# Two-layer hybrid trunk of HGRN, GLA, SSD and retention mixers

A Trainium2 kernel in Tile, and a series of changes to it. Each change is traced through the code, then its result is given.

Each layer projects the normalised input to four HGRN heads, two GLA pairs, two SSD groups and four retention heads, and adds the output projection of every pair of 128-row blocks into `xs`. Projections and output projections are generators in the deque `ready`; a mixer runs through `run`, and at each of its yields `fill` steps the front of `ready`, and now and then `spare[0]`, until that many nanoseconds are used up. Projection matmuls on TensorE use operands split into `hi` and `lo` parts and sum in the four `pp` banks, while mixers use the `sc`, `ms` and `po` banks; ScalarE and VectorE evacuate PSUM, and GpSimd helps to combine. Tile sets all semaphores and gives out the slots of `b4`, `b2`, `yh`, `yl`, `hi`, `lo` and `raw`, so the order in which the generators write their instructions decides whether every slot comes free.

## The inputs

The reference program's inputs, by name, type and shape:

~~~text
x: float32 [1, 1024, 1024]
c: float32 [1, 1024]
w_ada: float32 [2, 1024, 3072]
b_ada: float32 [2, 3072]
norm_g: float32 [2, 1024]
w_in: float32 [2, 1024, 7192]
hgrn_lb_logits: float32 [2, 512]
hgrn_onorm_g: float32 [2, 512]
ret_onorm_g: float32 [2, 512]
ssm_conv_w: float32 [2, 4, 1024]
ssm_conv_b: float32 [2, 1024]
ssm_dt_bias: float32 [2, 8]
ssm_a_log: float32 [2, 8]
ssm_d: float32 [2, 8]
ssm_norm_g: float32 [2, 512]
gla_w_gk2: float32 [2, 16, 256]
gla_b_gk2: float32 [2, 256]
gla_onorm_g: float32 [2, 512]
w_out: float32 [2, 2048, 1024]
final_g: float32 [1024]
~~~

## The kernel

This version passes the check below. Parts that the changes do not touch are left out, as marked.

~~~python
from collections import deque
from contextlib import ExitStack
import numpy as np
import concourse.bacc as bacc
import concourse.bass as bass
import concourse.tile as tile
from concourse import mybir
from concourse.bass_utils import run_bass_kernel_spmd
F32 = mybir.dt.float32
F32R = mybir.dt.float32r
I32 = mybir.dt.int32
U8 = mybir.dt.uint8
BF16 = mybir.dt.bfloat16
AF = mybir.ActivationFunctionType
ALU = mybir.AluOpType
MUL, ADD, SUB = ALU.mult, ALU.add, ALU.subtract
PSUM = bass.MemoryType.PSUM
P = 128
D = 1024
KT = D // P
L = 1024
NT = L // P
DEPTH = 2
EPS = 1e-6
C = 128
NC = L // C
RSQRT_SEED = 0x5F3759DF
LEVELS = (1, 2, 4, 8, 16)
AQ, AFG, AI, AG = 0, 512, 1024, 1536
RQ, RK, RV, RG = 2048, 2560, 3072, 3584
MZ, MX, MDT = 4096, 4608, 5632
GQ, GK, GV, GG, GLR = 5640, 5896, 6152, 6664, 7176
NDL = 24
F_UNITS, T_UNITS = {}, {}
F_COLS, T_COLS = [], []
def _f(name, col):
    F_UNITS[name] = len(F_COLS)
    F_COLS.append(col)
def _t(name, c0, c1):
    T_UNITS[name] = len(T_COLS)
    T_COLS.append((c0, c1))
# ... lines 42 to 59 left out
COLS, NCOLS = {}, 0
def _col(name, n):
    global NCOLS
    COLS[name] = (NCOLS, n)
    NCOLS += n
# ... lines 65 to 74 left out
ROWS, NROWS = {}, 0
def _row(name, n):
    global NROWS
    ROWS[name] = (NROWS, n)
    NROWS += n
# ... lines 80 to 85 left out
CST, NCST = {}, 0
def _cst(name, n):
    global NCST
    CST[name] = (NCST, n)
    NCST += n
# ... lines 91 to 99 left out
    def put(name, a):
        o, n = CST[name]
        out[:, o : o + n] = np.asarray(a).reshape(P, n)
# ... lines 103 to 117 left out
def level_masks():
    r = np.arange(P) % 32
    parts = [np.broadcast_to((r[:, None] == np.arange(32)[None, :])[:, None, :], (P, NC, 32))]
    for h in LEVELS:
        u = np.arange(16)
        t = (u // h) * 2 * h + h + u % h
        ok = (r[:, None] // (2 * h) == t[None, :] // (2 * h)) & (r[:, None] % (2 * h) < h)
        parts.append(np.broadcast_to(ok[:, None, :], (P, NC, 16)))
    return np.ascontiguousarray(np.concatenate([p.reshape(P, -1) for p in parts], axis=1).astype(np.float32))
def hybrid_trunk(ctx, nc, tc, t_in, out, gamma_c):
    vec, act, gp, pe = nc.vector, nc.scalar, nc.gpsimd, nc.tensor
    SL = 512
    cst = ctx.enter_context(tc.tile_pool(name="cst", bufs=1))
    wp = ctx.enter_context(tc.tile_pool(name="wp", bufs=4))
    big = ctx.enter_context(tc.tile_pool(name="big", bufs=11))
    mid = ctx.enter_context(tc.tile_pool(name="mid", bufs=5))
    yp = ctx.enter_context(tc.tile_pool(name="yp", bufs=4))
    sml = ctx.enter_context(tc.tile_pool(name="sml", bufs=4))
    pp = ctx.enter_context(tc.tile_pool(name="pp", bufs=4, space=PSUM))
    pm = ctx.enter_context(tc.tile_pool(name="pm", bufs=1, space=PSUM))
    seq = [0]
    def nm(s):
        seq[0] += 1
        return f"{s}_{seq[0]}"
    def big_t():
        return big.tile([P, 1024], F32, tag="b4", name=nm("b4"))
    def mid_t(n=512):
        return mid.tile([P, 512], F32, tag="b2", name=nm("b2"))[:, :n]
    def sm_t(tag, n, bufs=4, w=None):
        return sml.tile([P, w or n], F32, tag=tag, bufs=bufs, name=nm(tag))[:, :n]
    def ps_proj():
        return pp.tile([P, 512], F32, tag="pp", name=nm("pp"))
    def ps_mix(tag, bufs=1):
        return pm.tile([P, 512], F32, tag=tag, bufs=bufs, name=nm(tag))
    ready, spare, since = deque(), deque(), [0]
    def fill(ns):
        while ns > 0 and ready:
            try:
                d = next(ready[0])
            except StopIteration:
                ready.popleft()
                continue
            ns -= d
            since[0] += d
            if spare and since[0] >= 2500:
                since[0] = 0
                next(spare[0], None)
    def drain(*gens):
        while any(g in ready for g in gens):
            fill(1)
    def add(gen):
        ready.append(gen)
        return gen
    def run(mix):
        for ns in mix:
            fill(ns)
    cs = cst.tile([P, NCST], F32, name="cs")
    nc.scalar.dma_start(cs, t_in["cst"])
    cols = cst.tile([P, NCOLS], F32, name="cols")
    nc.sync.dma_start(cols, t_in["cols"])
    mk = cst.tile([P, 2 * (NC * 32 + 5 * NC * 16)], U8, name="mk")
    def k_(name, sub=None):
        o, n = CST[name]
        return cs[:, o : o + n]
    def col(name, j=None):
        o, n = COLS[name]
        return cols[:, o : o + n] if j is None else cols[:, o + j : o + j + 1]
    ident, upper, ones = k_("ident"), k_("upper"), k_("ones")
    after_r = cst.tile([P, P], F32R, name="after_r")
    vec.tensor_tensor(after_r, ones, upper, SUB)
    after = after_r.bitcast(F32)
    xs = cst.tile([P, NT, D], F32, name="xs")
    hh = [cst.tile([P, KT, 512], F32R, name=f"hh{i}") for i in range(2)]
    hl = [cst.tile([P, KT, 512], F32R, name=f"hl{i}") for i in range(2)]
    gate_b = cst.tile([P, D], F32, name="gate_b")
    ATs = [cst.tile([P, NC, C], F32, name=f"at{i}") for i in range(2)]
    Ds = cst.tile([P, 2 * NC * 32], F32, name="dg")
    gp.memset(Ds, 0.0)
    for i in range(2):
        gp.memset(ATs[i], 0.0)
    mhalf = cst.tile([P, 8], F32, name="mhalf")
    gp.memset(mhalf, -0.5)
    def rsqrt_of(ss, n, scale, eps):
        t = sm_t("rt", n, w=8)
        gp.tensor_scalar(t, ss, scale, eps, MUL, ADD)
        r = sm_t("ry", n, w=8)
        gp.tensor_tensor(r, t, mhalf[:, 0:n], ALU.pow)
        return r
    def bc(ap, shape):
        return ap.to_broadcast(shape)
    c_act = cst.tile([P, KT], F32, name="c_act")
    act.activation(c_act, col("c"), AF.Silu)
    gs = [cst.tile([P, KT], F32, name=f"gs{i}") for i in range(DEPTH)]
    sh = [cst.tile([P, KT], F32, name=f"sh{i}") for i in range(DEPTH)]
    def ada_sum(l, c0, n, out_):
        acc = big_t()[:, :n]
        out_.append(acc)
        for k in range(KT):
            for c in range(0, n, 512):
                w = wp.tile([P, 512], F32, tag="wa", bufs=1, name=nm("wa"))
                nc.sync.dma_start(w, t_in["w_ada"][l, k * P : (k + 1) * P, c0 + c : c0 + c + 512])
                ada_step(acc[:, c : c + 512], w, k)
                yield
    def ada_step(acc, w, k):
        if k == 0:
            vec.tensor_scalar(acc, w, c_act[:, 0:1], None, MUL)
        else:
            vec.scalar_tensor_tensor(acc, w, c_act[:, k : k + 1], acc, MUL, ADD)
    def columns_of(acc):
        n = acc.shape[1] // P
        ps = ps_mix("sc", 2)
        for j in range(n):
            pe.matmul(ps[:, j : j + 1], acc[:, j * P : (j + 1) * P], ones[:, 0:1], start=True, stop=True)
        return ps[:, 0:n]
    def set_shift(l, sums, k0=0):
        k = slice(k0, k0 + sums.shape[1])
        vec.tensor_tensor(sh[l][:, k], sums, col(("bsh", l))[:, k], ADD)
    def set_scale(l, sums, k0=0):
        k = slice(k0, k0 + sums.shape[1])
        vec.tensor_tensor(gs[l][:, k], sums, col(("bsc", l))[:, k], ADD)
        vec.scalar_tensor_tensor(gs[l][:, k], gs[l][:, k], 1.0, col(("ng", l))[:, k], ADD, MUL)
    def set_gate(l, acc):
        o, n = ROWS[("bg", l)]
        for i in range(2):
            s = slice(i * 512, i * 512 + 512)
            bgr = mid_t()
            nc.sync.dma_start(bgr, t_in["rows"][:, o + i * 512 : o + i * 512 + 512].partition_broadcast(P))
            ps = ps_mix("sc", 2)
            pe.matmul(ps, ones, acc[:, s], start=True, stop=True)
            vec.tensor_tensor(gate_b[:, s], ps, bgr, ADD)
    lb1 = cst.tile([P, 4], F32, name="lb1")
    om1 = cst.tile([P, 4], F32, name="om1")
# ... lines 250 to 262 left out
    def sum_squares(m, ss):
        junk = mid.tile([P, 1024], BF16, tag="b2", name=nm("junk"))
        act.activation(junk, xs[:, m, :], AF.Square, accum_out=ss)
    def squares(ms):
        ss = sm_t("ss", len(ms), w=8)
        for i, m in enumerate(ms):
            sum_squares(m, ss[:, i : i + 1])
        return ss
    def over_rms(ms, ss, engs=(gp,)):
        r = rsqrt_of(ss, len(ms), 1.0 / D, EPS)
        out_ = []
# ... lines 274 to 305 left out
    def split(raw, n, eng=vec):
        hi = wp.tile([P, SL], F32R, tag="hi", name=nm("whi"))[:, :n]
        lo = wp.tile([P, SL], F32R, tag="lo", name=nm("wlo"))[:, :n]
        act.copy(hi, raw)
        eng.tensor_tensor(lo, raw, hi.bitcast(F32), SUB)
        return hi, lo
    def raw_t(n):
        return wp.tile([P, SL], F32, tag="raw", bufs=2, name=nm("raw"))[:, :n]
    def load_f(l, name, s, eng=vec):
        raw = raw_t(512)
        nc.sync.dma_start(raw, t_in["wf"][l, F_UNITS[name]][:, s * 512 : (s + 1) * 512])
        return split(raw, 512, eng)
    def step_f(w, ps, half, k):
        hi, lo = w
        j = (k % 4) * P
        pe.matmul(ps, hi[:, j : j + P], hh[half][:, k, :], start=(k == 0), stop=False)
        pe.matmul(ps, lo[:, j : j + P], hh[half][:, k, :], start=False, stop=False)
        pe.matmul(ps, hi[:, j : j + P], hl[half][:, k, :], start=False, stop=(k == KT - 1))
    def proj_f(l, name, evac):
        pss = [ps_proj(), ps_proj()]
        for k in range(KT):
            if k % 4 == 0:
                w = load_f(l, name, k // 4)
            for half in range(2):
                step_f(w, pss[half], half, k)
                if k == KT - 1:
                    evac(half, pss[half])
                yield 640
    def first_f(l, names, evacs, order, mods, w, known=(KT, KT), first={}, made=0):
        pss = [[ps_proj(), ps_proj()] for _ in names]
        for n, (half, k) in enumerate(order):
# ... lines 337 to 341 left out
            for i, name in enumerate(names):
                if (i, k // 4) not in w:
                    w[(i, k // 4)] = load_f(l, name, k // 4)
                step_f(w[(i, k // 4)], pss[i][half], half, k)
                if k == KT - 1:
                    evacs[i](half, pss[i][half])
    def proj_t(l, name, evac):
        src = t_in["wt"][l, T_UNITS[name]]
        pss = [ps_proj() for _ in range(4)]
        for s in range(4):
            raw = raw_t(512)
            nc.sync.dma_start(raw, src[:, s * 512 : (s + 1) * 512])
            hi, lo = split(raw, 512)
            for k in (2 * s, 2 * s + 1):
                j = (k % 2) * 256
                for m in range(NT):
                    o = pss[m // 2][:, (m % 2) * 256 : (m % 2) * 256 + 256]
                    hhi = hh[m // 4][:, k, (m % 4) * P : (m % 4) * P + P]
                    hlo = hl[m // 4][:, k, (m % 4) * P : (m % 4) * P + P]
                    pe.matmul(o, hhi, hi[:, j : j + 256], start=(k == 0 and m % 2 == 0), stop=False,
                              skip_group_check=True)
                    pe.matmul(o, hhi, lo[:, j : j + 256], start=False, stop=False, skip_group_check=True)
                    pe.matmul(o, hlo, hi[:, j : j + 256], start=False, stop=(k == KT - 1), skip_group_check=True)
                    if k == KT - 1 and m % 2:
                        evac(m // 2, pss[m // 2].rearrange("p (m c) -> p m c", m=2))
                    yield 320
    def proj_pair(l, names, evac):
        src = t_in["wt"][l]
        for half in range(2):
            pss = [ps_proj() for _ in range(4)]
            for k in range(KT):
                raw = raw_t(512)
                for i, name in enumerate(names):
                    nc.sync.dma_start(raw[:, i * 256 : i * 256 + 256],
                                      src[T_UNITS[name]][:, k * 256 : k * 256 + 256])
                hi, lo = split(raw, 512)
                for m in range(4):
                    hhi = hh[half][:, k, m * P : m * P + P]
                    hlo = hl[half][:, k, m * P : m * P + P]
                    pe.matmul(pss[m], hhi, hi, start=(k == 0), stop=False)
                    pe.matmul(pss[m], hhi, lo, start=False, stop=False)
                    pe.matmul(pss[m], hlo, hi, start=False, stop=(k == KT - 1))
                    if k == KT - 1:
                        evac(4 * half + m, pss[m])
                    yield 690
    def proj_t_wide(l, name, evac, extra):
        src = t_in["wt"][l, T_UNITS[name]].rearrange("p (k c) -> p k c", k=KT)
        sx = t_in["wdl"][l].rearrange("p (k c) -> p k c", k=KT)
        W = 256 + NDL
        sl = []
        for k0 in (0, 3, 6):
            n = min(3, KT - k0)
            raw = big_t()[:, : n * W]
            r3 = raw.rearrange("p (k c) -> p k c", k=n)
            nc.sync.dma_start(r3[:, :, 0:256], src[:, k0 : k0 + n, :])
            nc.sync.dma_start(r3[:, :, 256:W], sx[:, k0 : k0 + n, :])
            hi = big.tile([P, 1024], F32R, tag="b4", name=nm("whi"))[:, : n * W]
            lo = big.tile([P, 1024], F32R, tag="b4", name=nm("wlo"))[:, : n * W]
            act.copy(hi, raw)
            vec.tensor_tensor(lo, raw, hi.bitcast(F32), SUB)
            sl.append((hi, lo))
        yield 0
        for half in range(2):
            pss = [ps_proj() for _ in range(4)]
            for k in range(KT):
                hi, lo = sl[k // 3]
                j = (k % 3) * W
                for q in range(4):
                    o = pss[q][:, :W]
                    hhi = hh[half][:, k, q * P : (q + 1) * P]
                    hlo = hl[half][:, k, q * P : (q + 1) * P]
                    pe.matmul(o, hhi, hi[:, j : j + W], start=(k == 0), stop=False)
                    pe.matmul(o, hhi, lo[:, j : j + W], start=False, stop=False)
                    pe.matmul(o, hlo, hi[:, j : j + W], start=False, stop=(k == KT - 1))
                    if k == KT - 1:
                        evac(half * 4 + q, pss[q][:, 0:256])
                        extra(half * 4 + q, pss[q][:, 256:W])
                    yield 350
    yT = {}
    outs, live = deque(), [0]
    def to_feature_major(l, y, kt, half, apart=False):
# ... lines 423 to 430 left out
        if apart:
            b = big.tile([P, 1024], F32R, tag="b4", name=nm("y"))
            hi, lo = b[:, 0:512], b[:, 512:1024]
        else:
            hi = yp.tile([P, 512], F32R, tag="yh", name=nm("yh"))
            lo = yp.tile([P, 512], F32R, tag="yl", name=nm("yl"))
# ... lines 437 to 440 left out
    def head_norm_gate(po, gt, half, eps):
        ss = sm_t("ss", 4, w=8)
        for c in range(4):
            junk = sml.tile([P, 256], BF16, tag="junk", bufs=1, name=nm("junk"))[:, :P]
            act.activation(junk, po[:, c, :], AF.Square, accum_out=ss[:, c : c + 1])
        r = rsqrt_of(ss, 4, 1.0 / P, eps)
        y = mid_t().rearrange("p (c v) -> p c v", c=4)
        for c in range(4):
            vec.scalar_tensor_tensor(y[:, c, :], po[:, c, :], r[:, c : c + 1], gt[:, half * 4 + c, :], MUL, MUL)
        return y
    def vector_scores(Q, Kt, f, nh, tiles, Dg, decay):
        seg = Q[0].shape[2]
        def q_at(s0, n):
            return Q[s0 // seg][:, :, s0 % seg : s0 % seg + n]
        def split2(a, h):
            return a.rearrange("p e (b two h) -> p e b two h", two=2, h=h)
# ... lines 457 to 466 left out
        T = f
# ... lines 468 to 471 left out
        for li, h in enumerate((1, 2, 4, 8, 16, 32, 64)):
# ... lines 473 to 514 left out
            T = Tn
# ... lines 516 to 539 left out
    def keys_token_major(Kt, half, ke):
        ps = ps_mix("sc", 2)
        for i in range(4):
            c = half * 4 + i
            pe.transpose(ps[:, i * P : (i + 1) * P], Kt[:, c * C : (c + 1) * C], ident)
        act.copy(ke, ps.rearrange("p (c d) -> p c d", c=4))
    def scan(l, kt, AT, q_at, ke_at, v, gt, decay, eps, apart=False, between=None):
        S = None
        y = [None, None]
        for half in range(2):
# ... lines 550 to 560 left out
            for i, c in enumerate(cs_):
                if S is not None:
                    pe.matmul(po[:, i, :], q_at(c), S, start=False, stop=True, skip_group_check=True)
                if c < NC - 1:
# ... lines 565 to 569 left out
                    S = Sn
# ... lines 571 to 582 left out
        def ev_q(half, ps):
            if half == 0:
                u["Q"] = big_t()
            q = u["Q"][:, half * 512 : half * 512 + 512]
            if h > 0:
                act.activation(q, ps, AF.Silu)
            else:
                act.activation(q, ps, AF.Sigmoid)
                vec.tensor_tensor(q, q, ps, MUL)
        def ev_f(half, ps):
            if half == 0:
                u["f"], u["K"] = big_t(), big_t()
            s = slice(half * 512, half * 512 + 512)
            act.activation(u["f"][:, s], ps, AF.Sigmoid)
            act.activation(u["K"][:, s], ps, AF.Sigmoid, scale=-1.0)
            if l > 0:
                vec.tensor_scalar(u["f"][:, s], u["f"][:, s], om1[:, h : h + 1], lb1[:, h : h + 1], MUL, ADD)
                vec.tensor_scalar(u["K"][:, s], u["K"][:, s], om1[:, h : h + 1], None, MUL)
        return [("aq", h), ("af", h)], [ev_q, ev_f]
    def hgrn_vg_wide(l, h, u, dl):
        def ev(m, ps):
            if m == 0:
                u["v"], u["g"] = vg_tiles()
            act.copy(u["v"][:, m, :], ps[:, 0:128])
            act.activation(u["g"][:, m, :], ps[:, 128:256], AF.Silu)
        yield from proj_t_wide(l, ("a", h), ev, lambda m, ps: act.copy(dl[:, m, :], ps))
    def hgrn_proj(l, h, u):
        for name, ev in zip(*hgrn_f(l, h, u)):
            yield from proj_f(l, name, ev)
        yield from vg_proj(l, ("a", h), u)
    def vg_tiles():
        return (big_t().rearrange("p (m c) -> p m c", m=NT), big_t().rearrange("p (m c) -> p m c", m=NT))
    def vg_proj(l, name, u):
        def ev(j, ps):
            if j == 0:
                u["v"], u["g"] = vg_tiles()
            vec.tensor_copy(u["v"][:, 2 * j : 2 * j + 2, :], ps[:, :, 0:128])
            act.activation(u["g"][:, 2 * j : 2 * j + 2, :], ps[:, :, 128:256], AF.Silu)
        yield from proj_t(l, name, ev)
    def hgrn_scores(l, h, u):
        u["T"] = []
        yield from vector_scores([u["Q"].unsqueeze(1)], u["K"], u["f"], 1, [ATs[h % 2]],
                                 Ds[:, (h % 2) * NC * 32 : (h % 2 + 1) * NC * 32], u["T"])
    def hgrn_scan(l, h, u):
        AT, Q, Kt, T = ATs[h % 2], u["Q"], u["K"], u["T"]
        ke = [mid_t().rearrange("p (c d) -> p c d", c=4) for _ in range(2)]
        for half in range(2):
            keys_token_major(Kt, half, ke[half])
        yield 200
        yield from scan(l, h, AT, lambda c: Q[:, c * C : (c + 1) * C], lambda c: ke[c // 4][:, c % 4, :],
                        u["v"], u["g"], lambda c: T[0][:, c : c + 1], EPS)
# ... lines 634 to 666 left out
    def gla_qk(l, p, u):
        def ev_q(half, ps):
            if half == 0:
                u["Q"] = [big_t().rearrange("p (e t) -> p e t", e=2) for _ in range(2)]
                for q in u["Q"]:
                    gp.memset(q[64:128, 0, :], 0.0)
                    gp.memset(q[0:64, 1, :], 0.0)
            act.copy(u["Q"][half][0:64, 0, :], ps[0:64, :])
            act.copy(u["Q"][half][64:128, 1, :], ps[64:128, :])
        def ev_k(half, ps):
            if half == 0:
                u["K"] = big_t()
            act.copy(u["K"][:, half * 512 : half * 512 + 512], ps)
        yield from proj_f(l, ("gq", p), ev_q)
        yield from proj_f(l, ("gk", p), ev_k)
    def gla_scores(l, u):
        u["T"] = []
        yield from vector_scores(u["Q"], u["K"], u["f"], 2, ATs, Ds, u["T"])
        ke = u["ke"] = big_t().rearrange("p (c d) -> p c d", c=NC)
        for half in range(2):
            keys_token_major(u["K"], half, ke[:, half * 4 : half * 4 + 4, :])
        yield 200
    def gla_scan(l, p, e, u, w):
        yield from scan(l, 12 + 2 * p + e, ATs[e], lambda c: u["Q"][c // 4][:, e, (c % 4) * C : (c % 4 + 1) * C],
                        lambda c: u["ke"][:, c, :], w["v"], w["g"], lambda c: u["T"][0][:, c : c + 1], 64.0 * EPS)
    def ret_tables():
        rt = big_t()
        nc.sync.dma_start(rt, t_in["rot"])
        return (rt[:, 0:512].rearrange("p (m d) -> p m d", m=NT), rt[:, 512:1024].rearrange("p (m d) -> p m d", m=NT))
    def ret_proj(l, h, tables, u):
        if not tables:
            tables.extend(ret_tables())
        def ev(m, ps):
            if m == 0:
                u["q"], u["k"] = vg_tiles()
                u["v"], u["g"] = vg_tiles()
            act.copy(u["q"][:, m, :], ps[:, 0:128])
            vec.tensor_copy(u["k"][:, m, :], ps[:, 128:256])
            vec.tensor_copy(u["v"][:, m, :], ps[:, 256:384])
            act.activation(u["g"][:, m, :], ps[:, 384:512], AF.Silu)
            if m % 4 == 3:
                ms_ = slice(m - 3, m + 1)
                for qk in ("q", "k"):
                    x = u[qk][:, ms_, :].rearrange("p m (e d) -> p m e d", e=2)
                    t = mid_t().rearrange("p (m e d) -> p m e d", m=4, e=2)
                    for dst, by in ((t, tables[1]), (x, tables[0])):
                        vec.tensor_tensor(dst, x, bc(by[:, ms_, :].unsqueeze(2), [P, 4, 2, 64]), MUL)
                    gp.tensor_tensor(x[:, :, 0, :], x[:, :, 0, :], t[:, :, 1, :], SUB)
                    gp.tensor_tensor(x[:, :, 1, :], x[:, :, 1, :], t[:, :, 0, :], ADD)
        yield from proj_pair(l, (("rqk", h), ("rvg", h)), ev)
    def ret_mix(l, h, u, between=None):
        AT = ATs[h % 2]
        QT, KTt = big_t(), big_t()
        for half in range(2):
            for src, dst, tag in ((u["q"], QT, "sc"), (u["k"], KTt, ("ms", "po")[half])):
                ps = ps_mix(tag, 2 if tag == "sc" else 1)
                for i in range(4):
                    pe.transpose(ps[:, i * P : (i + 1) * P], src[:, half * 4 + i, :], ident)
                act.copy(dst[:, half * 512 : half * 512 + 512], ps)
            yield 1500
        o, _ = CST["rke"]
        vec.tensor_scalar(u["k"], u["k"], cs[:, o + h : o + h + 1], None, MUL)
        ke = u["k"]
        o, _ = CST["rmask"]
        rm = cs[:, o + h * P : o + (h + 1) * P]
        oe, _ = CST["reps"]
        for half in range(2):
            ps = ps_mix("sc", 2)
            for i in range(4):
                c = half * 4 + i
                pe.matmul(ps[:, i * P : (i + 1) * P], KTt[:, c * C : (c + 1) * C], QT[:, c * C : (c + 1) * C],
                          start=True, stop=True)
            vec.tensor_tensor(AT[:, half * 4 : half * 4 + 4, :], ps.rearrange("p (c t) -> p c t", c=4),
                              bc(rm.unsqueeze(1), [P, 4, P]), MUL)
            yield 200
        yield 600
        yield from scan(l, 4 + h, AT, lambda c: QT[:, c * C : (c + 1) * C], lambda c: ke[:, c, :], u["v"], u["g"],
                        lambda c: gamma_c[h], cs[:, oe + h : oe + h + 1], h >= 2, between)
    def ssd_steps(l, dl, st):
        def rowb(name, n):
            t = sm_t("rb" + str(name[0]), n, bufs=1)
            o, _ = ROWS[name]
            nc.sync.dma_start(t, t_in["rows"][:, o : o + n].partition_broadcast(P))
            return t
        def t64(tag):
            return sm_t(tag, 64, bufs=1)
        dtb, al, dsk = rowb(("dtb", l), 8), rowb(("alog", l), 8), rowb(("dsk", l), 8)
        act.activation(al, al, AF.Exp)
        tmp = mid_t()
        v, e, q, r = (tmp[:, 64 * i : 64 * i + 64] for i in range(4))
        v3 = v.rearrange("p (c h) -> p c h", c=NC)
        vec.tensor_tensor(v3, dl[:, :, 0:8], bc(dtb.unsqueeze(1), [P, NC, 8]), ADD)
        vec.scalar_tensor_tensor(e, v, -1.0, v, MUL, ALU.max)
        act.activation(e, e, AF.Exp, scale=-1.0)
        vec.tensor_scalar(q, e, 2.0, None, ADD)
        vec.reciprocal(q, q)
        vec.tensor_tensor(e, e, q, MUL)
        vec.tensor_tensor(q, e, e, MUL)
        vec.tensor_scalar(r, q, 2.0 / 17.0, 2.0 / 15.0, MUL, ADD)
        for n in (13, 11, 9, 7, 5, 3, 1):
            vec.tensor_tensor(r, r, q, MUL)
            vec.tensor_scalar(r, r, 2.0 / n, None, ADD)
        vec.tensor_tensor(r, r, e, MUL)
        dt = t64("dt")
        vec.scalar_tensor_tensor(dt, v, 0.0, r, ALU.max, ADD)
        la = tmp[:, 256:320]
        vec.scalar_tensor_tensor(la.rearrange("p (c h) -> p c h", c=NC), dt.rearrange("p (c h) -> p c h", c=NC), -1.0,
                                 bc(al.unsqueeze(1), [P, NC, 8]), MUL, MUL)
        yield 12000
        ps = ps_mix("ms")
        pe.matmul(ps[:, 0:64], upper, la, start=True, stop=True)
        pe.matmul(ps[:, 64:128], after, la, start=True, stop=True)
        pe.matmul(ps[:, 128:192], ones, la, start=True, stop=True)
        ex = sm_t("dx", 192, bufs=1)
        act.activation(ex, ps[:, 0:192], AF.Exp)
        lah = sml.tile([P, 64], F32R, tag="lah", bufs=1, name=nm("lah"))
        vec.tensor_copy(lah, la)
        lal = t64("lal")
        vec.tensor_tensor(lal, la, lah.bitcast(F32), SUB)
        w = t64("dw")
        vec.tensor_tensor(w, ex[:, 64:128], dt, MUL)
        def v3_(a):
            return a.rearrange("p (c h) -> p c h", c=NC)
        st.update(dt=v3_(dt), la=(v3_(lah.bitcast(F32)), v3_(lal)), ec=v3_(ex[:, 0:64]), w=v3_(w),
                  dec=v3_(ex[:, 128:192]), dsk=dsk)
    def conv(l, ch, u, name):
        o, _ = COLS[("cw", l)]
        w = [cols[:, o + ch * 4 + j : o + ch * 4 + j + 1] for j in range(4)]
        t = []
        def ev(half, ps):
            if half == 0:
                t.append(big_t())
                u[name] = big_t()
            raw, acc = t[0], u[name]
            s = slice(half * 512, half * 512 + 512)
            act.copy(raw[:, s], ps)
            act.activation(acc[:, s], ps, AF.Identity, bias=col(("cb", l), ch), scale=w[3])
            if half == 1:
                for d in (1, 2, 3):
                    vec.scalar_tensor_tensor(acc[:, d:], raw[:, : L - d], w[3 - d], acc[:, d:], MUL, ADD)
                act.activation(acc, acc, AF.Silu)
        return ev
    def to_token_major(u, src, name):
        dst = big_t()
        for half in range(2):
            ps = ps_proj()
            for i in range(4):
                c = half * 4 + i
                pe.transpose(ps[:, i * P : (i + 1) * P], u[src][:, c * C : (c + 1) * C], ident)
            act.copy(dst[:, half * 512 : half * 512 + 512], ps)
            yield 430
        u[name] = dst.rearrange("p (c d) -> p c d", c=NC)
    def ssd_bc(l, g, u):
        yield from proj_f(l, ("mb", g), conv(l, 4 + g, u, "B"))
        yield from proj_f(l, ("mc", g), conv(l, 6 + g, u, "C"))
    def ssd_xz(l, g, u):
        yield from proj_f(l, ("mx", g, 0), conv(l, 2 * g, u, "f0"))
        yield from to_token_major(u, "B", "Bt")
        yield from proj_f(l, ("mx", g, 1), conv(l, 2 * g + 1, u, "f1"))
        yield from to_token_major(u, "f0", "x0")
        def ev(j, ps):
            if j == 0:
                u["z"] = vg_tiles()
            for i in range(2):
                act.activation(u["z"][i][:, 2 * j : 2 * j + 2, :], ps[:, :, i * 128 : i * 128 + 128], AF.Silu)
        yield from proj_t(l, ("mz", g), ev)
        yield from to_token_major(u, "f1", "x1")
    def ssd_mix(l, g, u, st, between):
        hs = slice(4 * g, 4 * g + 4)
        x = (u["x0"], u["x1"])
        M, pls = {}, {}
        def scores(half):
            ps = ps_mix("sc", 2)
            for i in range(4):
                c = half * 4 + i
                pe.matmul(ps[:, i * P : (i + 1) * P], u["B"][:, c * C : (c + 1) * C], u["C"][:, c * C : (c + 1) * C],
                          start=True, stop=True)
            M[half] = mid_t().rearrange("p (c t) -> p c t", c=4)
            vec.tensor_tensor(M[half], ps.rearrange("p (c t) -> p c t", c=4), bc(upper.unsqueeze(1), [P, 4, P]), MUL)
        def factors(c):
            lvs = []
            for part in st["la"]:
                lv = mid.tile([P, 512], F32R, tag="b2", name=nm("lv"))
                gp.tensor_tensor(lv.rearrange("p (h t) -> p h t", h=4), bc(upper.unsqueeze(1), [P, 4, P]),
                                 bc(part[:, c, hs].unsqueeze(2), [P, 4, P]), MUL)
                lvs.append(lv)
            return lvs
        def decays(c, lvs):
            pl = ps_mix("sc", 2)
            for i_, lv in enumerate(lvs):
                pe.matmul(pl, after_r, lv, start=(i_ == 0), stop=(i_ == 1))
            A = mid_t().rearrange("p (h t) -> p h t", h=4)
            act.activation(A, pl.rearrange("p (h t) -> p h t", h=4), AF.Exp)
            vec.tensor_tensor(A, A, bc(M[c // 4][:, c % 4, :].unsqueeze(1), [P, 4, P]), MUL)
            return A
        def weighted(c):
            xdt = sm_t("s1", 256, bufs=5)
            xd = sm_t("s1", 256, bufs=5)
            xw = sm_t("s1", 256, bufs=5) if c < NC - 1 else None
            for dst, by in ((xdt, "dt"), (xw, "w"), (xd, "dsk")):
                for j in range(2):
                    if dst is None:
                        continue
                    hj = slice(4 * g + 2 * j, 4 * g + 2 * j + 2)
                    sc_ = st[by][:, hj] if by == "dsk" else st[by][:, c, hj]
                    gp.tensor_tensor(dst[:, j * 128 : j * 128 + 128].rearrange("p (h d) -> p h d", h=2),
                                     x[j][:, c, :].rearrange("p (h d) -> p h d", h=2),
                                     bc(sc_.unsqueeze(2), [P, 2, 64]), MUL)
            return xdt, xw, xd
        S = None
        y = {}
        ss = {}
        scores(0)
        lvs = factors(0)
        yield 3500
        nxt = decays(0, lvs)
        lvs = factors(1)
        xs_ = weighted(0)
        yield 2000
        for c in range(NC):
# ... lines 887 to 925 left out
            if c < NC - 1:
                S = Sn
# ... lines 928 to 930 left out
            junk = sml.tile([P, 256], BF16, tag="junk", bufs=1, name=nm("junk"))
            act.activation(junk, yc, AF.Square, accum_out=ss[half][:, i : i + 1])
            yield 1500
            if i == 3:
                r = rsqrt_of(ss[half], 4, 1.0 / 256.0, EPS)
                for j in range(2):
                    yield 5500 if j == 0 else 1000
                    yn = y[half].rearrange("p (c e d) -> p c e d", c=4, e=2)[:, :, j, :]
                    for i_ in range(4):
                        vec.tensor_scalar(yn[:, i_, :], yn[:, i_, :], r[:, i_ : i_ + 1], None, MUL)
                    yield 1500
                    to_feature_major(l, yn, 8 + 2 * g + j, half)
    def out_w(l, kts, nh):
        w = []
        for kt in kts:
            raw = raw_t(512)
            nc.sync.dma_start(raw, t_in["w_out"][l, kt * P : (kt + 1) * P, nh * 512 : (nh + 1) * 512])
            gp.tensor_tensor(raw, raw, gate_b[:, nh * 512 : (nh + 1) * 512], MUL)
            w.append(split(raw, 512))
        return w
    def out_unit(l, kts, w, m, nh):
        ps = ps_proj()
        n = 0
        o = (m % 4) * P
        for kt, (hi, lo) in zip(kts, w):
            yh, yl = yT[(l, kt, m // 4)]
            for a, b in ((yh, hi), (yh, lo), (yl, hi)):
                pe.matmul(ps, a[:, o : o + P], b, start=(n == 0), stop=(n == 3 * len(kts) - 1))
                n += 1
        xv = xs[:, m, nh * 512 : (nh + 1) * 512]
        vec.tensor_tensor(xv, xv, ps, ADD)
        yield 640 * len(kts)
    def out_proj(l, kts):
        for nh in range(2):
            w = out_w(l, kts, nh)
            for m in range(NT):
                yield from out_unit(l, kts, w, m, nh)
    def out_tiles(l, kts, w, ms, after):
        if not w:
            w.extend(out_w(l, kts, nh) for nh in range(2))
        for m in ms:
            for nh in range(2):
                for ns in out_unit(l, kts, w[nh], m, nh):
                    yield ns
                after(m, nh)
    fin = {}
    def final_gain():
        if "fg" not in fin:
            fin["fg"] = big_t()
            o, n = ROWS["fg"]
            nc.sync.dma_start(fin["fg"], t_in["rows"][:, o : o + n].partition_broadcast(P))
        return fin["fg"]
    def scaled_squares(xv, ss):
        junk = mid.tile([P, 1024], BF16, tag="b2", name=nm("junk"))[:, : xv.shape[1]]
        act.activation(junk, xv, AF.Square, scale=D ** -0.5, accum_out=ss)
    def final_scale(m, r):
        yo = big_t()
        vec.scalar_tensor_tensor(yo, xs[:, m, :], r, final_gain(), MUL, MUL)
        nc.sync.dma_start(out[m * P : (m + 1) * P, :], yo)
    def final_rms(t, more):
        r = sm_t("ry", 1, w=8)
        gp.tensor_scalar(r, t, more, None, ADD)
        gp.tensor_tensor(r, r, mhalf[:, 0:1], ALU.pow)
        return r
# ... lines 995 to 1022 left out
    dls = [cst.tile([P, NT, NDL], F32, tag="dl", name=f"dl{l}") for l in range(DEPTH)]
    u, w0, acc, known = {}, {}, {}, [0, 0]
    names, evacs = hgrn_f(0, 0, u)
    def ada_piece(i, n=2 * P):
        acc[i] = mid_t(2 * n)
        for k in range(KT):
            w = yp.tile([P, 512], F32, tag=("yh", "yl")[k % 2], name=nm("wa"))
# ... lines 1030 to 1037 left out
    def ada_set(i):
        a = acc[i]
        sums = columns_of(a[:, 256:512]), columns_of(a[:, 0:256])
        set_scale(0, sums[0], 2 * i)
        set_shift(0, sums[1], 2 * i)
        for half in range(2):
            known[half] += 2
    ada = iter([])
    def ada_steps(n):
        for _ in range(n):
            next(ada, None)
    def all_pieces():
        for i in range(KT // 2):
            yield from ada_piece(i)
# ... lines 1052 to 1064 left out
    def mod(half):
        yield from modulated(0, half, None, xT[half])
    def load_masks():
        mk32 = big_t()[:, : NC * 32 + 5 * NC * 16]
        nc.sync.dma_start(mk32, t_in["masks"])
        o = 0
        for n in (NC * 32,) + 5 * (NC * 16,):
            vec.tensor_copy(mk[:, 2 * o : 2 * o + 2 * n].rearrange("p (e n) -> p e n", e=2),
                            bc(mk32[:, o : o + n].unsqueeze(1), [P, 2, n]))
            o += n
# ... lines 1075 to 1084 left out
    lower_bounds()
    def add_out(l, kts):
        outs.append(add(out_proj(l, kts)))
    for l in range(DEPTH):
        more = l + 1 < DEPTH
        dl = dls[l]
        wg = cst.tile([16, 256], F32, tag="wg", name=f"wg{l}")
# ... lines 1092 to 1100 left out
        for h in range(4):
# ... lines 1102 to 1104 left out
            elif h < 3 and more:
                spare.append(ada_sum(l + 1, D * (h - 1), D, acc))
            if h == 2:
                add_out(l, (0, 1))
            if h < 3:
                p = add(hgrn_proj(l, h + 1, nu))
            else:
                p = add(gla_qk(l, 0, nu))
                pv = add(vg_proj(l, ("g", 0), nu))
            if h > 0:
                run(hgrn_scores(l, h, u))
# ... lines 1116 to 1118 left out
            run(hgrn_scan(l, h, u))
            drain(p)
            if spare:
                for _ in spare.popleft():
                    pass
                sums_of[h] = acc[0]
            u = nu
        for _ in steps:
            pass
        fs = []
        for p in range(2):
            drain(pv)
            if p == 0:
                add_out(l, (2, 3))
            w1 = {}
            pv = add(vg_proj(l, ("g", 2 * p + 1), w1))
            if p == 0:
                run(gla_gates(l, dl, wg, fs))
            else:
                add_out(l, (12, 13))
            nu = {}
            pq = add(gla_qk(l, 1, nu) if p == 0 else ssd_bc(l, 0, nu))
            u["f"] = fs[p]
            run(gla_scores(l, u))
            run(gla_scan(l, p, 0, u, u))
            drain(pv)
            if p == 0:
                pv = add(vg_proj(l, ("g", 2), nu))
            run(gla_scan(l, p, 1, u, w1))
            drain(pq)
            u = nu
        def more_x(u_):
            px.append(add(ssd_xz(l, 1, u_)))
        for g in range(2):
            if g == 0:
                px = [add(ssd_xz(l, g, u))]
            drain(px.pop())
            nu = {}
            if g == 0:
                add_out(l, (14, 15))
                p = add(ssd_bc(l, 1, nu))
            else:
                add_out(l, (8, 9))
                tables = []
                p = add(ret_proj(l, 0, tables, nu))
            run(ssd_mix(l, g, u, st, lambda: more_x(nu) if g == 0 else None))
            drain(p)
            u = nu
        add_out(l, (10, 11))
        fill(5000)
        for h in range(3):
            nu = {}
            p = ret_proj(l, h + 1, tables, nu)
            ready.appendleft(p)
            run(ret_mix(l, h, u))
            if h == 1:
                add_out(l, (4, 5))
            drain(p)
            fill(5000)
            u = nu
        last, xr = [], []
        def next_norm(m, nh):
            if m % 2 and nh:
                xr.extend(over_rms((m - 1, m), squares((m - 1, m))))
            if (m, nh) in ((6, 1), (7, 0)):
                if not mods:
                    mods.append(modulated(l + 1, 0, xr))
                next(mods[0])
        mods = []
        tail = next_norm if more else final_after
        run(ret_mix(l, 3, u, lambda: outs.append(add(out_tiles(l, (6, 7), last, range(4), tail)))))
        drain(outs.pop())
        drain(add(out_tiles(l, (6, 7), last, range(4, NT), tail)))
        live[0] = 0
        outs.clear()
# ... lines 1194 to 1198 left out
def kernel(**inputs):
    a = {k: np.asarray(v) for k, v in inputs.items()}
    w = a["w_in"].reshape(DEPTH, KT, P, -1).transpose(0, 2, 1, 3)
    wf = np.stack([w[:, :, :, c : c + 128] for c in F_COLS], axis=1)
    wt = np.stack([np.concatenate([w[:, :, :, c0 : c0 + 128], w[:, :, :, c1 : c1 + 128]], axis=3)
                   for c0, c1 in T_COLS], axis=1)
    wdl = np.concatenate([w[:, :, :, MDT : MDT + 8], w[:, :, :, GLR : GLR + 16]], axis=3)
    cols = np.zeros((P, NCOLS), np.float32)
    def put(name, v):
        o, n = COLS[name]
        cols[:, o : o + n] = v.reshape(P, n)
    def by_part(v):
        return v.reshape(-1, P).T
# ... lines 1212 to 1214 left out
    def putr(name, v):
        o, n = ROWS[name]
        rows[0, o : o + n] = v
# ... lines 1218 to 1247 left out
    t_in = {n: nc.dram_tensor(f"in_{n}", v.shape, mybir.dt.from_np(v.dtype), kind="ExternalInput").ap()
            for n, v in arrays.items()}
    out = nc.dram_tensor("out", (L, D), F32, kind="ExternalOutput").ap()
# ... lines 1251 to 1256 left out
~~~

## The check

Each version is built for the chip and then run in the instruction-level simulator with its race detector on. The run must end, and the outputs must be finite and agree with the reference within bounds. A version can fail by a data race (a PSUM bank conflict among them), a semaphore race, a deadlock, NaN or inf, wrong values, a read of memory that it has not written, or a refusal by the build. The simulator fills memory that was never written with NaN and refuses most reads of bytes that still belong to an earlier tile. Tile gives a tile its slot at its first write; tiles of one tag take their slots in the order in which the code first writes them, while other ready work may be reordered; a deadlock over slots is found when the kernel is built.

## Change 1, to the kernel above

This one passes the check and is taken as given; some later changes start from it.

~~~diff
--- before.py
+++ after.py
@@ -365,25 +365,6 @@
                     if k == KT - 1 and m % 2:
                         evac(m // 2, pss[m // 2].rearrange("p (m c) -> p m c", m=2))
                     yield 320
-    def proj_pair(l, names, evac):
-        src = t_in["wt"][l]
-        for half in range(2):
-            pss = [ps_proj() for _ in range(4)]
-            for k in range(KT):
-                raw = raw_t(512)
-                for i, name in enumerate(names):
-                    nc.sync.dma_start(raw[:, i * 256 : i * 256 + 256],
-                                      src[T_UNITS[name]][:, k * 256 : k * 256 + 256])
-                hi, lo = split(raw, 512)
-                for m in range(4):
-                    hhi = hh[half][:, k, m * P : m * P + P]
-                    hlo = hl[half][:, k, m * P : m * P + P]
-                    pe.matmul(pss[m], hhi, hi, start=(k == 0), stop=False)
-                    pe.matmul(pss[m], hhi, lo, start=False, stop=False)
-                    pe.matmul(pss[m], hlo, hi, start=False, stop=(k == KT - 1))
-                    if k == KT - 1:
-                        evac(4 * half + m, pss[m])
-                    yield 690
     def proj_t_wide(l, name, evac, extra):
         src = t_in["wt"][l, T_UNITS[name]].rearrange("p (k c) -> p k c", k=KT)
         sx = t_in["wdl"][l].rearrange("p (k c) -> p k c", k=KT)
@@ -693,27 +674,28 @@
         rt = big_t()
         nc.sync.dma_start(rt, t_in["rot"])
         return (rt[:, 0:512].rearrange("p (m d) -> p m d", m=NT), rt[:, 512:1024].rearrange("p (m d) -> p m d", m=NT))
-    def ret_proj(l, h, tables, u):
+    def ret_qk(l, h, tables, u):
         if not tables:
             tables.extend(ret_tables())
-        def ev(m, ps):
-            if m == 0:
+        cos, sin = tables
+        def ev(j, ps):
+            if j == 0:
                 u["q"], u["k"] = vg_tiles()
-                u["v"], u["g"] = vg_tiles()
-            act.copy(u["q"][:, m, :], ps[:, 0:128])
-            vec.tensor_copy(u["k"][:, m, :], ps[:, 128:256])
-            vec.tensor_copy(u["v"][:, m, :], ps[:, 256:384])
-            act.activation(u["g"][:, m, :], ps[:, 384:512], AF.Silu)
-            if m % 4 == 3:
-                ms_ = slice(m - 3, m + 1)
-                for qk in ("q", "k"):
-                    x = u[qk][:, ms_, :].rearrange("p m (e d) -> p m e d", e=2)
-                    t = mid_t().rearrange("p (m e d) -> p m e d", m=4, e=2)
-                    for dst, by in ((t, tables[1]), (x, tables[0])):
-                        vec.tensor_tensor(dst, x, bc(by[:, ms_, :].unsqueeze(2), [P, 4, 2, 64]), MUL)
-                    gp.tensor_tensor(x[:, :, 0, :], x[:, :, 0, :], t[:, :, 1, :], SUB)
-                    gp.tensor_tensor(x[:, :, 1, :], x[:, :, 1, :], t[:, :, 0, :], ADD)
-        yield from proj_pair(l, (("rqk", h), ("rvg", h)), ev)
+            ms_ = slice(2 * j, 2 * j + 2)
+            c2 = cos[:, ms_, :]
+            s2 = sin[:, ms_, :]
+            for qk, o in (("q", 0), ("k", 128)):
+                act.copy(u[qk][:, ms_, :], ps[:, :, o : o + 128])
+            for qk in ("q", "k"):
+                x1, x2 = u[qk][:, ms_, 0:64], u[qk][:, ms_, 64:128]
+                t = mid_t().rearrange("p (i m d) -> p i m d", i=4, m=2)
+                vec.tensor_tensor(t[:, 0], x1, c2, MUL)
+                vec.tensor_tensor(t[:, 1], x2, s2, MUL)
+                vec.tensor_tensor(t[:, 2], x1, s2, MUL)
+                vec.tensor_tensor(t[:, 3], x2, c2, MUL)
+                gp.tensor_tensor(u[qk][:, ms_, 0:64], t[:, 0], t[:, 1], SUB)
+                gp.tensor_tensor(u[qk][:, ms_, 64:128], t[:, 2], t[:, 3], ADD)
+        yield from proj_t(l, ("rqk", h), ev)
     def ret_mix(l, h, u, between=None):
         AT = ATs[h % 2]
         QT, KTt = big_t(), big_t()
@@ -723,13 +705,13 @@
                 for i in range(4):
                     pe.transpose(ps[:, i * P : (i + 1) * P], src[:, half * 4 + i, :], ident)
                 act.copy(dst[:, half * 512 : half * 512 + 512], ps)
-            yield 1500
         o, _ = CST["rke"]
         vec.tensor_scalar(u["k"], u["k"], cs[:, o + h : o + h + 1], None, MUL)
         ke = u["k"]
         o, _ = CST["rmask"]
         rm = cs[:, o + h * P : o + (h + 1) * P]
         oe, _ = CST["reps"]
+        yield 1200
         for half in range(2):
             ps = ps_mix("sc", 2)
             for i in range(4):
@@ -1160,22 +1142,21 @@
             else:
                 add_out(l, (8, 9))
                 tables = []
-                p = add(ret_proj(l, 0, tables, nu))
+                add(ret_qk(l, 0, tables, nu))
+                p = add(vg_proj(l, ("rvg", 0), nu))
             run(ssd_mix(l, g, u, st, lambda: more_x(nu) if g == 0 else None))
             drain(p)
             u = nu
-        add_out(l, (10, 11))
-        fill(5000)
         for h in range(3):
             nu = {}
-            p = ret_proj(l, h + 1, tables, nu)
-            ready.appendleft(p)
+            if h == 0:
+                add_out(l, (10, 11))
+            add(ret_qk(l, h + 1, tables, nu))
+            p = add(vg_proj(l, ("rvg", h + 1), nu))
             run(ret_mix(l, h, u))
-            if h == 1:
-                add_out(l, (4, 5))
             drain(p)
-            fill(5000)
             u = nu
+        add_out(l, (4, 5))
         last, xr = [], []
         def next_norm(m, nh):
             if m % 2 and nh:
~~~

## Change 2, to the kernel above

~~~diff
--- before.py
+++ after.py
@@ -708,11 +708,11 @@
                 ms_ = slice(m - 3, m + 1)
                 for qk in ("q", "k"):
                     x = u[qk][:, ms_, :].rearrange("p m (e d) -> p m e d", e=2)
-                    t = mid_t().rearrange("p (m e d) -> p m e d", m=4, e=2)
-                    for dst, by in ((t, tables[1]), (x, tables[0])):
-                        vec.tensor_tensor(dst, x, bc(by[:, ms_, :].unsqueeze(2), [P, 4, 2, 64]), MUL)
-                    gp.tensor_tensor(x[:, :, 0, :], x[:, :, 0, :], t[:, :, 1, :], SUB)
-                    gp.tensor_tensor(x[:, :, 1, :], x[:, :, 1, :], t[:, :, 0, :], ADD)
+                    tc_, ts = (mid_t().rearrange("p (m e d) -> p m e d", m=4, e=2) for _ in range(2))
+                    for t, by in ((tc_, tables[0]), (ts, tables[1])):
+                        vec.tensor_tensor(t, x, bc(by[:, ms_, :].unsqueeze(2), [P, 4, 2, 64]), MUL)
+                    gp.tensor_tensor(x[:, :, 0, :], tc_[:, :, 0, :], ts[:, :, 1, :], SUB)
+                    gp.tensor_tensor(x[:, :, 1, :], ts[:, :, 0, :], tc_[:, :, 1, :], ADD)
         yield from proj_pair(l, (("rqk", h), ("rvg", h)), ev)
     def ret_mix(l, h, u, between=None):
         AT = ATs[h % 2]
~~~

The change computes the rotation in `ret_proj` from two separate `mid_t` tiles, `tc_` and `ts`, instead of one tile and an in-place product in `x`. Two things are to be checked: whether the five `b2` slots can hold both products beside the tiles that the interleaved mixer keeps live, and whether the halves of `tc_` and `ts` combine into the same rotated values as before.

`mid` has five `b2` slots. `tc_` and `ts` are written and read inside one call of `ev`, with no yield between; the second `gp.tensor_tensor` is their last reader, for q and then for k. In the printed lines `ret_mix` itself keeps in `b2` only the `y` of `head_norm_gate`. `ssd_mix` keeps an `M`, up to two `A` and two `lv`, so there the products may have to wait. The two `lv` are freed by `pe.matmul(pl, after_r, lv, ...)`, which needs an `sc` slot and no new `b2` tile. The `pp` tiles are freed by the four copies ahead of the rotation, and the next `split` needs no `b2` tile and may be moved ahead of a waiting product, so TensorE can reach the matmuls that free the `lv`, and no circle forms.

`x` now keeps its unscaled values until both VectorE products have read it; Tile orders the two GpSimd writes of `x` behind those reads. The first half becomes x0·cos − x1·sin, from `tc_[:, :, 0, :]` and `ts[:, :, 1, :]`. The second becomes x0·sin + x1·cos. These are the same products and sums, with only the operands of `ADD` exchanged.

Verdict: it passes the check.

Result: the version passed the check.

## Change 3, on top of change 1

~~~diff
--- before.py
+++ after.py
@@ -365,6 +365,25 @@
                     if k == KT - 1 and m % 2:
                         evac(m // 2, pss[m // 2].rearrange("p (m c) -> p m c", m=2))
                     yield 320
+    def proj_pair(l, names, evac):
+        src = t_in["wt"][l]
+        for half in range(2):
+            pss = [ps_proj() for _ in range(4)]
+            for k in range(KT):
+                raw = raw_t(512)
+                for i, name in enumerate(names):
+                    nc.sync.dma_start(raw[:, i * 256 : i * 256 + 256],
+                                      src[T_UNITS[name]][:, k * 256 : k * 256 + 256])
+                hi, lo = split(raw, 512)
+                for m in range(4):
+                    hhi = hh[half][:, k, m * P : m * P + P]
+                    hlo = hl[half][:, k, m * P : m * P + P]
+                    pe.matmul(pss[m], hhi, hi, start=(k == 0), stop=False)
+                    pe.matmul(pss[m], hhi, lo, start=False, stop=False)
+                    pe.matmul(pss[m], hlo, hi, start=False, stop=(k == KT - 1))
+                    if k == KT - 1:
+                        evac(4 * half + m, pss[m])
+                    yield 690
     def proj_t_wide(l, name, evac, extra):
         src = t_in["wt"][l, T_UNITS[name]].rearrange("p (k c) -> p k c", k=KT)
         sx = t_in["wdl"][l].rearrange("p (k c) -> p k c", k=KT)
@@ -939,9 +958,11 @@
             for a, b in ((yh, hi), (yh, lo), (yl, hi)):
                 pe.matmul(ps, a[:, o : o + P], b, start=(n == 0), stop=(n == 3 * len(kts) - 1))
                 n += 1
+            if n < 3 * len(kts):
+                yield 640
         xv = xs[:, m, nh * 512 : (nh + 1) * 512]
         vec.tensor_tensor(xv, xv, ps, ADD)
-        yield 640 * len(kts)
+        yield 640
     def out_proj(l, kts):
         for nh in range(2):
             w = out_w(l, kts, nh)
~~~

The change puts the definition of `proj_pair` back and lets `out_unit` yield between its `kts` with the sum in `ps` still open. Two things are to be checked: whether every other user of `ps_proj` can get its `pp` slots while an `out_unit` is paused, and whether the `yh`, `yl` and weight tiles stay in place until the resumed matmuls have read them.

Apart from `first_f`, which no printed mixer calls, the printed users of `ps_proj` are `proj_f`, `proj_t`, `proj_t_wide`, `to_token_major` and `out_unit`, all stepped through `ready`; the restored `proj_pair` has no caller. `add` appends, `fill` takes the steps of `ready` from `ready[0]` alone, and the version it starts from has no `ready.appendleft(p)`. A paused `out_unit` is therefore `ready[0]` and takes the next step, so no other generator writes a `pp` tile while its `ps` is open.

The mixers write PSUM in between through `ps_mix`: two `sc`, one `ms` and one `po` bank beside four `pp` banks, eight in all. The Trainium skill's PSUM page states that a first matmul clears the written-bits of its own bank only, so the open sum keeps its bits and the later matmuls add.

The resumed matmuls are accessors of the `yh`, `yl`, `hi` and `lo` tiles, and Tile frees a tile only after its last accessor. No printed mixer calls `split`, and no other generator of `ready` steps during the pause, so the weights block nobody. `drain` steps a generator to its end, so a drained `out_proj` leaves no open sum. The steps still total 640 · `len(kts)`.

Verdict: it passes the check.

Result: the version passed the check.

## Change 4, on top of change 2

~~~diff
--- before.py
+++ after.py
@@ -957,9 +957,11 @@
             for a, b in ((yh, hi), (yh, lo), (yl, hi)):
                 pe.matmul(ps, a[:, o : o + P], b, start=(n == 0), stop=(n == 3 * len(kts) - 1))
                 n += 1
+            if n < 3 * len(kts):
+                yield 640
         xv = xs[:, m, nh * 512 : (nh + 1) * 512]
         vec.tensor_tensor(xv, xv, ps, ADD)
-        yield 640 * len(kts)
+        yield 640
     def out_proj(l, kts):
         for nh in range(2):
             w = out_w(l, kts, nh)
@@ -1158,23 +1160,24 @@
                 add_out(l, (14, 15))
                 p = add(ssd_bc(l, 1, nu))
             else:
-                add_out(l, (8, 9))
                 tables = []
                 p = add(ret_proj(l, 0, tables, nu))
+                add_out(l, (8, 9))
             run(ssd_mix(l, g, u, st, lambda: more_x(nu) if g == 0 else None))
             drain(p)
             u = nu
-        add_out(l, (10, 11))
-        fill(5000)
         for h in range(3):
             nu = {}
             p = ret_proj(l, h + 1, tables, nu)
             ready.appendleft(p)
+            if h == 0:
+                add_out(l, (10, 11))
             run(ret_mix(l, h, u))
             if h == 1:
                 add_out(l, (4, 5))
             drain(p)
-            fill(5000)
+            if h > 0:
+                fill(5000)
             u = nu
         last, xr = [], []
         def next_norm(m, nh):
~~~

The change adds a yield inside `out_unit`, queues `(8, 9)` behind `ret_proj` and `(10, 11)` inside the retention loop behind the next `ret_proj`, and drops early fills. Two things are to be checked: whether the `pp` slots suffice when `ready.appendleft(p)` overtakes a paused `out_unit`, and whether the `yh` and `yl` tiles of each pair are consumed before later outputs need their slots.

`out_unit` can stop with `ps` open, and `ready.appendleft(p)` then lets four `pss` compete for three free `pp` slots. That is a fault, but the retention loop is written after `ssd_mix`. The `yh` and `yl` tiles of `(8, 9)` now have their readers behind `ret_proj`, which is `ready[0]` during `ssd_mix` of g = 1.

There `yield 3500`, `yield 2000` and eight `yield 1500` take 6 + 3 + 24 steps of 690: step 29 is the first `ev`. The last of these 1500 ends half 0 and starts half 1 before `y[0]` is read for `j = 1`. Any further yield only brings this forward.

Eleven `b4` slots hold `C`, `Bt`, `x0`, `x1`, two `z`, the 1024-column `y[0]`, the tables, q, k and v. `u["g"]` is the twelfth. Without it no `pss` of half 0 is freed, and half 1's first matmul waits for `pp`. `tc.manual_schedule(engines={nc.tensor.engine})` keeps TensorE in the written order, so the chunk matmuls and transposes that would free a `b4` tile stand behind it.

Verdict: it deadlocks.

Result: the version deadlocked.

~~~text
DeadlockException: Deadlock detected!
Tile rbdsk_1913_11855 (needed by I-11856, InstDMACopy from kernel.py::749) is waiting for a slot of tag 'rbdsk' of pool 'sml' (bufs=1); all of that tag's slots are held by rbdsk_144_1139.
Tile wa_1929_11936 (needed by I-11937, InstDMACopy from kernel.py::218) is waiting for a slot of tag 'wa' of pool 'wp' (bufs=1); all of that tag's slots are held by wa_1926_11911.
Tile b4_1232_8315 (needed by I-8319, InstActivation from kernel.py::706) is waiting for a slot of tag 'b4' of pool 'big' (bufs=11); all of that tag's slots are held by b4_1075_7496, b4_1100_7629, b4_1119_7740, b4_1138_7955, b4_1139_7956, b4_1140_7983, b4_1147_8007, b4_1168_8080, b4_1229_8312, b4_1230_8313, b4_1231_8314.
[cut]
~~~

## Change 5, on top of change 1

~~~diff
--- before.py
+++ after.py
@@ -135,6 +135,7 @@
     sml = ctx.enter_context(tc.tile_pool(name="sml", bufs=4))
     pp = ctx.enter_context(tc.tile_pool(name="pp", bufs=4, space=PSUM))
     pm = ctx.enter_context(tc.tile_pool(name="pm", bufs=1, space=PSUM))
+    dr = ctx.enter_context(tc.tile_pool(name="dr", bufs=1, space=bass.MemoryType.DRAM))
     seq = [0]
     def nm(s):
         seq[0] += 1
@@ -183,9 +184,11 @@
         o, n = COLS[name]
         return cols[:, o : o + n] if j is None else cols[:, o + j : o + j + 1]
     ident, upper, ones = k_("ident"), k_("upper"), k_("ones")
-    after_r = cst.tile([P, P], F32R, name="after_r")
-    vec.tensor_tensor(after_r, ones, upper, SUB)
-    after = after_r.bitcast(F32)
+    after = cst.tile([P, P], F32, name="after")
+    vec.tensor_tensor(after, ones, upper, SUB)
+    from_mid = cst.tile([P, P], F32, name="from_mid")
+    vec.tensor_scalar(from_mid[0:64, :], upper[0:64, :], -1.0, None, ADD)
+    vec.tensor_copy(from_mid[64:P, :], upper[64:P, :])
     xs = cst.tile([P, NT, D], F32, name="xs")
     hh = [cst.tile([P, KT, 512], F32R, name=f"hh{i}") for i in range(2)]
     hl = [cst.tile([P, KT, 512], F32R, name=f"hl{i}") for i in range(2)]
@@ -759,17 +762,20 @@
         pe.matmul(ps[:, 0:64], upper, la, start=True, stop=True)
         pe.matmul(ps[:, 64:128], after, la, start=True, stop=True)
         pe.matmul(ps[:, 128:192], ones, la, start=True, stop=True)
+        pe.matmul(ps[0:64, 192:320], la, from_mid, start=True, stop=True)
         ex = sm_t("dx", 192, bufs=1)
         act.activation(ex, ps[:, 0:192], AF.Exp)
-        lah = sml.tile([P, 64], F32R, tag="lah", bufs=1, name=nm("lah"))
-        vec.tensor_copy(lah, la)
-        lal = t64("lal")
-        vec.tensor_tensor(lal, la, lah.bitcast(F32), SUB)
+        cum, cumT = t64("cum"), mid_t(P)[0:64, :]
+        vec.tensor_copy(cumT, ps[0:64, 192:320])
+        pe.transpose(ps[:, 320:384], cumT, ident[0:64, 0:64])
+        vec.tensor_copy(cum, ps[:, 320:384])
+        cumd = dr.tile([64, P], F32, name=f"cum{l}")
+        nc.sync.dma_start(cumd, cumT)
         w = t64("dw")
         vec.tensor_tensor(w, ex[:, 64:128], dt, MUL)
         def v3_(a):
             return a.rearrange("p (c h) -> p c h", c=NC)
-        st.update(dt=v3_(dt), la=(v3_(lah.bitcast(F32)), v3_(lal)), ec=v3_(ex[:, 0:64]), w=v3_(w),
+        st.update(dt=v3_(dt), cum=v3_(cum), cumd=cumd, ec=v3_(ex[:, 0:64]), w=v3_(w),
                   dec=v3_(ex[:, 128:192]), dsk=dsk)
     def conv(l, ch, u, name):
         o, _ = COLS[("cw", l)]
@@ -826,19 +832,14 @@
             M[half] = mid_t().rearrange("p (c t) -> p c t", c=4)
             vec.tensor_tensor(M[half], ps.rearrange("p (c t) -> p c t", c=4), bc(upper.unsqueeze(1), [P, 4, P]), MUL)
         def factors(c):
-            lvs = []
-            for part in st["la"]:
-                lv = mid.tile([P, 512], F32R, tag="b2", name=nm("lv"))
-                gp.tensor_tensor(lv.rearrange("p (h t) -> p h t", h=4), bc(upper.unsqueeze(1), [P, 4, P]),
-                                 bc(part[:, c, hs].unsqueeze(2), [P, 4, P]), MUL)
-                lvs.append(lv)
-            return lvs
-        def decays(c, lvs):
-            pl = ps_mix("sc", 2)
-            for i_, lv in enumerate(lvs):
-                pe.matmul(pl, after_r, lv, start=(i_ == 0), stop=(i_ == 1))
             A = mid_t().rearrange("p (h t) -> p h t", h=4)
-            act.activation(A, pl.rearrange("p (h t) -> p h t", h=4), AF.Exp)
+            r0 = c * 8 + 4 * g
+            nc.sync.dma_start(A, st["cumd"][r0 : r0 + 4, :].unsqueeze(0).to_broadcast([P, 4, P]))
+            for h in range(4):
+                gp.tensor_scalar(A[:, h, :], A[:, h, :], st["cum"][:, c, 4 * g + h : 4 * g + h + 1], 0.0, SUB, ALU.min)
+            return A
+        def decays(c, A):
+            act.activation(A, A, AF.Exp)
             vec.tensor_tensor(A, A, bc(M[c // 4][:, c % 4, :].unsqueeze(1), [P, 4, P]), MUL)
             return A
         def weighted(c):
@@ -939,9 +940,11 @@
             for a, b in ((yh, hi), (yh, lo), (yl, hi)):
                 pe.matmul(ps, a[:, o : o + P], b, start=(n == 0), stop=(n == 3 * len(kts) - 1))
                 n += 1
+            if n < 3 * len(kts):
+                yield 640
         xv = xs[:, m, nh * 512 : (nh + 1) * 512]
         vec.tensor_tensor(xv, xv, ps, ADD)
-        yield 640 * len(kts)
+        yield 640
     def out_proj(l, kts):
         for nh in range(2):
             w = out_w(l, kts, nh)
~~~

The change forms the SSD decays from cumulative sums, stored in the DRAM tile `cumd` and broadcast back by DMA, instead of matmuls with `after_r`, and adds a yield inside `out_unit`. Two things are to be checked: whether every read of `cumd` in `factors` follows the write from `cumT`, and whether `A` after `SUB` and `ALU.min` holds the exponent that the matmuls gave wherever `M` is nonzero.

`factors` reads `st["cumd"]`, which `st.update` sets after `nc.sync.dma_start(cumd, cumT)` is written. Both DMAs leave the sync queue. The Trainium skill's DMA page states that a queue does not order a read behind a write and that the completion semaphore does; `cumd` is a tile of `dr`, so Tile sets that wait.

Row `c * 8 + h` of `cumT` is the running sum of `la` minus the sum over the first 64 steps. `cum` is its transpose, and `r0 = c * 8 + 4 * g` picks the matching rows, so the offset cancels in `SUB`. What is left is the sum of `la` over s < r ≤ t, which `after_r` and `upper` formed. `la` is never positive: for t ≥ s `ALU.min` changes nothing, and for t < s it gives 0, where `M` is zero.

The added yield is harmless: `add` only appends, so a paused `out_unit` is `ready[0]` and resumes before another `ps_proj` user.

Verdict: it passes the check.

Result: the version passed the check.

## Change 6, on top of change 2

~~~diff
--- before.py
+++ after.py
@@ -957,9 +957,11 @@
             for a, b in ((yh, hi), (yh, lo), (yl, hi)):
                 pe.matmul(ps, a[:, o : o + P], b, start=(n == 0), stop=(n == 3 * len(kts) - 1))
                 n += 1
+            if n < 3 * len(kts):
+                yield 640
         xv = xs[:, m, nh * 512 : (nh + 1) * 512]
         vec.tensor_tensor(xv, xv, ps, ADD)
-        yield 640 * len(kts)
+        yield 640
     def out_proj(l, kts):
         for nh in range(2):
             w = out_w(l, kts, nh)
@@ -1158,9 +1160,9 @@
                 add_out(l, (14, 15))
                 p = add(ssd_bc(l, 1, nu))
             else:
-                add_out(l, (8, 9))
                 tables = []
                 p = add(ret_proj(l, 0, tables, nu))
+                add_out(l, (8, 9))
             run(ssd_mix(l, g, u, st, lambda: more_x(nu) if g == 0 else None))
             drain(p)
             u = nu
@@ -1170,11 +1172,14 @@
             nu = {}
             p = ret_proj(l, h + 1, tables, nu)
             ready.appendleft(p)
+            if h == 0:
+                add_out(l, (10, 11))
             run(ret_mix(l, h, u))
             if h == 1:
                 add_out(l, (4, 5))
             drain(p)
-            fill(5000)
+            if h > 0:
+                fill(5000)
             u = nu
         last, xr = [], []
         def next_norm(m, nh):
~~~

The change adds a yield inside `out_unit`, queues `(8, 9)` behind `ret_proj`, adds an `add_out(l, (10, 11))` call in the retention loop's first pass, and skips that pass's closing fill. Two things are to be checked: whether each pair of `kts` is added into `xs` exactly once per layer, and whether the `pp` slots suffice when `ready.appendleft(p)` overtakes a paused `out_unit`.

`add_out(l, (10, 11))` still stands before the retention loop, so pass `h == 0` queues that pair a second time and `xs` would receive it twice. A sum paused in `out_unit` would also keep one of four `pp` slots from an overtaking `pss`. Both faults lie in the retention loop, and `ssd_mix` of g = 1 is written earlier.

In that mixer `ret_proj` is `ready[0]`, with `(8, 9)` behind it. The yields 3500, 2000 and eight of 1500 take 33 steps of 690: step 29 calls the first `ev`. Three more steps end half 0, and the next one, still in the last of these 1500, begins half 1 while `y[0]` is still to be read for `j = 1`. More yields only hasten it.

`C`, `Bt`, `x0`, `x1`, two `z`, the 1024-column `y[0]`, the tables, q, k and v fill eleven `b4` slots. `u["g"]` waits, so no `pss` of half 0 is freed and half 1's first matmul waits. `tc.manual_schedule(engines={nc.tensor.engine})` keeps TensorE's matmuls in the written order, and those that would free a `b4` slot come behind.

Verdict: it deadlocks.

Result: the version deadlocked.

~~~text
DeadlockException: Deadlock detected!
Tile rbdsk_1941_12011 (needed by I-12012, InstDMACopy from kernel.py::749) is waiting for a slot of tag 'rbdsk' of pool 'sml' (bufs=1); all of that tag's slots are held by rbdsk_144_1139.
Tile wa_1957_12092 (needed by I-12093, InstDMACopy from kernel.py::218) is waiting for a slot of tag 'wa' of pool 'wp' (bufs=1); all of that tag's slots are held by wa_1954_12067.
Tile b4_1232_8315 (needed by I-8319, InstActivation from kernel.py::706) is waiting for a slot of tag 'b4' of pool 'big' (bufs=11); all of that tag's slots are held by b4_1075_7496, b4_1100_7629, b4_1119_7740, b4_1138_7955, b4_1139_7956, b4_1140_7983, b4_1147_8007, b4_1168_8080, b4_1229_8312, b4_1230_8313, b4_1231_8314.
[cut]
~~~
